# A change to a kernel

A Trainium2 kernel in raw Bass. Each change is traced through the code before it is run; then its result is given, and at the end why.

## The inputs

From the reference program:

~~~python
D_MODEL = 1024
BATCH = 1
SEQ = 256
DEPTH = 1
HEAD_DIM = 64
NSA_HEADS = 8
NSA_KV_HEADS = 2
NSA_GROUP = NSA_HEADS // NSA_KV_HEADS
NSA_WIDTH = NSA_HEADS * HEAD_DIM
NSA_KV_WIDTH = NSA_KV_HEADS * HEAD_DIM
CMP_LEN = 32
CMP_STRIDE = 16
CMP_HIDDEN = 128
SEL_BLOCK = 64
TOP_N = 8
WINDOW = 512
Q_BLOCK = 128
FORCE_BONUS = 1000.0
RWKV_HEADS = 8
RWKV_HEAD_DIM = 64
RWKV_WIDTH = RWKV_HEADS * RWKV_HEAD_DIM
DECAY_RANK = 64
AAA_RANK = 64
GATE_RANK = 128
GN_EPS = 64e-5
MEM_TOKENS = 256
MEM_HEADS = 4
MEM_HEAD_DIM = 128
MEM_WIDTH = MEM_HEADS * MEM_HEAD_DIM
N_BRANCHES = 3
BRANCH_WIDTH = 512
N_EXPERTS = 32
TOP_K = 4
EXPERT_FF = 1024
SWIGLU_ALPHA = 1.702
SWIGLU_LIMIT = 7.0
ROPE_THETA = 10000.0
RMS_EPS = 1e-6
SHIFT_WIDTH = 3 * RWKV_WIDTH + DECAY_RANK + AAA_RANK + GATE_RANK
IN_SPLITS = (NSA_WIDTH, 6 * NSA_KV_WIDTH, 3 * NSA_HEADS, SHIFT_WIDTH, MEM_WIDTH, N_BRANCHES * D_MODEL)
kernel_name = "hybrid_nsa_rwkv7_memory_moe"
~~~

The reference program's inputs, by name, type and shape:

~~~text
x: float32 [1, 256, 1024]
mem: float32 [1, 256, 1024]
g_mix: float32 [1, 1024]
g_mem: float32 [1, 1024]
w_in: float32 [1, 1024, 6680]
b_merge: float32 [1, 3072]
nsa_q_norm: float32 [1, 64]
nsa_k_norm: float32 [1, 3, 64]
cmp_pe: float32 [1, 2, 32, 64]
cmp_w1: float32 [1, 2, 2048, 128]
cmp_b1: float32 [1, 2, 128]
cmp_w2: float32 [1, 2, 128, 64]
rwkv_shift_mix: float32 [1, 1792]
rwkv_w0: float32 [1, 512]
rwkv_w_up: float32 [1, 64, 512]
rwkv_a0: float32 [1, 512]
rwkv_a_up: float32 [1, 64, 512]
rwkv_g_up: float32 [1, 128, 512]
rwkv_k_k: float32 [1, 512]
rwkv_k_a: float32 [1, 512]
rwkv_r_k: float32 [1, 8, 64]
rwkv_ln_w: float32 [1, 512]
rwkv_ln_b: float32 [1, 512]
mem_w_kv: float32 [1, 1024, 1024]
mem_q_norm: float32 [1, 128]
mem_k_norm: float32 [1, 128]
w_branch: float32 [1, 3, 512, 1024]
w_out: float32 [1, 1024, 1024]
g_ffn: float32 [1, 1024]
router_w: float32 [1, 1024, 32]
router_b: float32 [1, 32]
exp_w1: float32 [1, 32, 1024, 2048]
exp_b1: float32 [1, 32, 2048]
exp_w2: float32 [1, 32, 1024, 1024]
exp_b2: float32 [1, 32, 1024]
~~~

## The kernel

This version passes the check below. Parts that the changes do not touch are left out, as marked.

~~~python
from contextlib import ExitStack
import numpy as np
import concourse.bass as bass
from concourse import mybir
ALU = mybir.AluOpType
ACT = mybir.ActivationFunctionType
AX = mybir.AxisListType
F32 = mybir.dt.float32
U32 = mybir.dt.uint32
I32 = mybir.dt.int32
P = 128
D = 1024
S = 256
TT = S // P
KD = D // P
DH = 64
NH = 8
NG = 2
CMP_L, CMP_ST = 32, 16
NC = (S - CMP_L) // CMP_ST + 1
CH = 64
NCH = S // CH
MH, MD = 4, 128
NE, TOPK, FF = 32, 4, 1024
CAP = 64
ROUNDS = -(-S // CAP)
NEG = -1.0e30
EPS = 1e-6
# ... lines 29 to 35 stand in the diff
                  ("mq_n", 1), ("mk_n", 1)):
    VEC[_name] = (sum(n for _, n in VEC.values()), _n)
NVEC = sum(n for _, n in VEC.values())
CONST = {}
for _name, _n in (("ident", P), ("low", P), ("upp", P), ("uppi", P), ("heads", P), ("before", P), ("ones", P),
                  ("up1", P), ("up2", P), ("up4", P), ("up8", P), ("up16", P), ("up32", P),
                  ("lo1", P), ("lo2", P), ("lo4", P), ("lo8", P), ("lo16", P),
                  ("causal", 2 * P), ("cmpneg", 2 * NC), ("cmpok", 2 * NC), ("cos", 2 * DH), ("sin", 2 * DH),
                  ("twice", CAP), ("ccos", DH), ("csin", DH), ("slots", CAP), ("experts", NE), ("half", 32), ("gn_eps", 1)):
# ... lines 45 to 82 left out
    put("slots", np.tile(np.arange(CAP), (P, 1)))
# ... lines 84 to 87 left out
UNITS = ([("cmp", g, t, 4, 0) for t in range(TT) for g in range(NG)]
         + [(kind, g * 4 + h, t, 4 if t == 0 else 2, t + 1) for kind in ("slc", "win") for g in range(NG)
            for t in range(TT) for h in ((0,) if t == 0 else (0, 2))]
         + [("mem", h, t, 2, 2) for t in range(TT) for h in (0, 2)])
# ... lines 92 to 102 stand in the diff
        jobs += [("X", n, b) for b in range(4)]
# ... lines 104 to 130 stand in the diff
        + [("logits",), ("rank",), ("gateT",)])
# ... lines 132 to 141 stand in the diff
 decay_done k_sq rk_done tilde_done MT_init lg_ss lg_exp
 state_done y_sq ob_done mix_done x1_sq x1_r xn2_done sel_done gat_done scratch_free x1_done
# ... lines 144 to 147 left out
        self.tensor, self.size, self.at = tensor, size, 0
    def take(self, *dims, parts=P):
        n = int(np.prod(dims))
        assert self.at + n <= self.size, (self.at, n)
        v = self.tensor[0:parts, self.at:self.at + n]
        self.at += n
        if len(dims) == 2:
            v = v.rearrange("p (a b) -> p a b", a=dims[0])
        elif len(dims) == 3:
            v = v.rearrange("p (a b c) -> p a b c", a=dims[0], b=dims[1])
        elif len(dims) == 4:
            v = v.rearrange("p (a b c d) -> p a b c d", a=dims[0], b=dims[1], c=dims[2])
        return v
class Steps:
    def __init__(self, eng, own, bank_free, bank_full):
        self.eng, self.own, self.bank_free, self.bank_full = eng, own, bank_free, bank_full
        self.counts, self.last = {}, None
    def do(self, ins, sem=None):
        sem = sem or self.own
        self.counts[sem.name] = self.counts.get(sem.name, 0) + 1
        ins.then_inc(sem, 1)
        self.last = (sem, self.counts[sem.name])
    def free(self, ins, job):
        b, used = BANK[job]
        ins.then_inc(self.bank_free[b], 1)
        self.last = (self.bank_free[b], used + 1)
    def full(self, job):
        b, used = BANK[job]
        self.eng.wait_ge(self.bank_full[b], used + 1)
    def settle(self):
        self.eng.wait_ge(*self.last)
def bc(ap, axis, n):
    v = ap.unsqueeze(axis)
    shape = list(v.shape)
    shape[axis] = n
    return v.to_broadcast(shape)
def build(nc, ins, out):
    with ExitStack() as ctx:
        arena_size = (nc.sbuf_bytes_remaining - 256) // 4
        arena = Arena(ctx.enter_context(nc.sbuf_tensor("arena", [P, arena_size], F32)), arena_size)
        psum = ctx.enter_context(nc.psum_tensor("banks", [P, NB, 512], F32))
        s = {n: ctx.enter_context(nc.semaphore(n)) for n in SEMS}
        bank_full = [ctx.enter_context(nc.semaphore(f"bank_full{b}")) for b in range(NB)]
        bank_free = [ctx.enter_context(nc.semaphore(f"bank_free{b}")) for b in range(NB)]
        w1_in = [ctx.enter_context(nc.semaphore(f"weights_in{b}")) for b in range(N1)]
        moe_in = [ctx.enter_context(nc.semaphore(f"moe_in{b}")) for b in range(N2)]
        A = arena
        slots = [A.take(UNIT) for _ in range(N1)]
# ... lines 196 to 201 left out
        def V(name, i=None):
            o, n = VEC[name]
            return vec[:, o:o + n] if i is None else vec[:, o + i:o + i + 1]
        ident = C("ident")
        hw0, ha0, hbm, omka = A.take(4), A.take(4), A.take(24), A.take(4)
        router_w = A.take(KD, NE)
        router_b = A.take(NE)
# ... lines 209 to 218 stand in the diff
        pbuf = A.take(14, S + 1)
        qk = A.take(TT, 12, DH)
        kcv = A.take(TT, 2, P)
        vg = A.take(TT, 280)
# ... lines 223 to 229 stand in the diff
        rs, rr = A.take(24), A.take(24)
        rsm, rrm = A.take(16), A.take(16)
# ... lines 232 to 235 left out
        kcT = A.take(2, NC, parts=DH)
        osum, omem = A.take(TT, NH, DH), A.take(TT, MH, MD)
        shared = A.at
        rot1, rot2 = A.take(TT, 12, DH), A.take(TT, 12, DH)
        sqx = rot1.rearrange("p a b c -> p (a b c)")[:, 0:D]
        A.at = shared
# ... lines 242 to 247 stand in the diff
        Rb, Rk = A.take(16, P), A.take(16, P)
        til = {w: A.take(NH, S, parts=DH) for w in "abkr"}
        gg, bon = A.take(4, S), A.take(4, S)
        DC = A.take(NH, NCH, parts=DH)
        tok = {w: A.take(TT, NH, DH) for w in "vkb"}
        KA = A.take(16, P)
        scratch = A.at
        dE, Dc = A.take(16, CH + 1), A.take(16, CH + 1)
        Di, aa, kkn, tmp = A.take(4, S), A.take(4, S), A.take(4, S), A.take(4, S)
# ... lines 257 to 264 stand in the diff
        yb = A.take(4, S)
# ... lines 266 to 274 stand in the diff
        rankR, gateR = A.take(TT, ROUNDS * NE + 2), A.take(TT, ROUNDS * NE + 2)
        b1_sb = A.take(NE, 16)
# ... lines 277 to 280 left out
        osb = A.take(D)
        pgt = A.take(2, S)
# ... lines 283 to 290 stand in the diff
        et, es, er = A.take(TT, 4), A.take(TT), A.take(TT)
# ... lines 292 to 301 stand in the diff
            b, used = BANK[job]
            eng.wait_ge(bank_free[b], used + 1)
# ... lines 304 to 309 left out
        block = ctx.enter_context(nc.Block())
        @block.sync
# ... lines 312 to 318 stand in the diff
                    "cmp1": ("hid",), "branch0": ("branch", 0, 6), "branch1": ("branch", 1, 6),
                    "branch2": ("branch", 2, 6), "out0": ("out", 1, 1), "out1": ("out", 1, 1)}
            last |= {w: (w, 1) for w in ("q", "kc", "vg", "qm", "km", "vm")}
            last |= {f"merge{n}": ("merge", 4 * n + 2) for n in range(6)}
            for n, name in enumerate(W1_UNITS):
# ... lines 324 to 329 stand in the diff
                                     (nwt.rearrange("p a b -> p (a b)"), ins["head_norms"].partition_broadcast(P)),
                                     (kn0, ins["cmp_norm"].partition_broadcast(NC)),
                                     (pe_sb.rearrange("p a b -> p (a b)"), ins["cmp_pe"]),
# ... lines 333 to 339 stand in the diff
            filled(sp, last["out1"])
            sp.sem_inc(s["h_full"], 4)
            sp.sem_inc(s["o_half"], 1)
            sp.sem_inc(s["o_full"], 1)
            rounds = load_rounds(sp)
            with sp.Fori(0, rounds) as r:
                with sp.Fori(0, NE) as e:
                    for j in range(N2):
                        if j < 4:
                            sp.wait_ge(s["h_full"], (r * NE + e) * 4 + (j + 1))
                        else:
                            sp.wait_ge(s["o_half"] if j == 4 else s["o_full"], r * NE + e + 1)
                        sp.dma_start(slots2[j], ins["experts"][bass.ds(e, 1), j].rearrange("e p n -> (e p) n")
                                     ).then_inc(moe_in[j], 16)
            sp.wait_ge(s["y_out"], TT)
            sp.dma_start(out.rearrange(rows, p=P), x1).then_inc(s["x_out"], 16)
            sp.wait_ge(s["x_out"], 16)
        @block.gpsimd
        def _(eng):
            def inv_sqrt(after, n, dst, src, width, sem, parts=P):
                eng.wait_ge(after, n)
# ... lines 361 to 367 stand in the diff
            inv_sqrt(s["qk_ss"], 1, rr, rs, 24, s["qk_r"])
            inv_sqrt(s["qm_sq"], 1, rrm, rsm, 16, s["qm_r"])
            inv_sqrt(s["kc_sq"], 1, cr2, cs2, 2, s["kc_r"], NC)
            inv_sqrt(s["x1_sq"], 1, rstd[:, 4:6], stat[:, 4:6], 2, s["x1_r"])
        @block.vector
        def _(eng):
            v = Steps(eng, s["v_step"], bank_free, bank_full)
            do, free, full, settle = v.do, v.free, v.full, v.settle
            tt, ts, stt, cp = eng.tensor_tensor, eng.tensor_scalar, eng.scalar_tensor_tensor, eng.tensor_copy
            def row_max(dst, src):
# ... lines 378 to 407 stand in the diff
                for c in (ct, ct + 1):
                    do(stt(pp[:, c, :], pp[:, c, :], V("mix", c), pbuf[:, c, 1:S + 1], ALU.mult, ALU.add),
                       s["pp_done"])
            eng.wait_ge(s["small_in"], 144)
            eng.wait_ge(s["qk_sq"], 1)
# ... lines 413 to 424 stand in the diff
            settle()
# ... lines 426 to 429 left out
            def rope(dst, src, a, b, cos, sin, heads):
                do(tt(a, src, bc(cos, 1, heads), ALU.mult))
                do(tt(b[..., 0:half], src[..., half:DH], bc(sin[:, 0:half], 1, heads), ALU.mult))
                do(tt(b[..., half:DH], src[..., 0:half], bc(sin[:, half:DH], 1, heads), ALU.mult))
                settle()
# ... lines 435 to 444 stand in the diff
            n = 0
            for g in range(NG):
                for par in range(2):
                    for h in range(2):
                        for j in range(2):
                            n += 1
                            ins_ = cp(R[DH * par:DH * par + DH, j, 8 * h:8 * h + 8, g * NC:(g + 1) * NC],
                                      src[DH * g:DH * g + DH, j, par, :, h:h + NC])
                            if n == 16:
# ... lines 454 to 459 stand in the diff
            settle()
            free(tt(hx, hid[:, :, 0:30], bc(hbias, 2, 30), ALU.add), ("hid",))
# ... lines 462 to 546 left out
            for u in range(len(UNITS)):
                factor(u)
# ... lines 549 to 554 stand in the diff
            taken(eng, ("omT", 1))
            eng.wait_ge(s["wa_done"], 2)
            do(ts(pp[:, 13, :], pp[:, 13, :], 0.5, 0.5, ALU.mult, ALU.add), s["xg_done"])
# ... lines 558 to 666 left out
            do(tt(yb, yb, bc(V("ln_b"), 2, S), ALU.add))
            settle()
# ... lines 669 to 674 stand in the diff
                    full(job)
                    taken(eng, ("merge", n * KD + ct))
# ... lines 677 to 685 left out
            eng.wait_ge(s["late_in"], 32)
            for t in range(TT):
                for q in range(2):
                    full(("out", t, q))
                    xv = x1[:, t, q * 512:(q + 1) * 512]
# ... lines 691 to 697 stand in the diff
            eng.wait_ge(s["x1_r"], 1)
            for t in range(TT):
                do(ts(xn2[:, t, :], x1[:, t, :], rstd[:, 4 + t:5 + t], None, ALU.mult), s["xn2_done"])
# ... lines 701 to 723 left out
            for t in range(TT):
                for k in range(TOPK):
                    one = idf[:, t, k:k + 1]
                    dst = gat[:, t, :] if k == 0 else rk1[:, t, :]
# ... lines 728 to 765 left out
            def take(number):
                eng.wait_ge(s["g_full"], number)
                eng.tensor_tensor(xg.rearrange("p (b k) n -> p b k n", b=2),
                                  psum[:, 4:6, :].rearrange("p b (k n) -> p b k n", k=4),
                                  bc(V("g_ffn").rearrange("p (b k) -> p b k", b=2), 3, 2 * CAP),
                                  ALU.mult).then_inc(s["xg_ready"], 1)
            take(1)
            rounds = load_rounds(eng)
            with eng.Fori(0, rounds) as r:
                with eng.Fori(0, NE // 2) as i:
                    it = r * (NE // 2) + i
                    for k in range(2):
# ... lines 778 to 780 left out
                                x_ = eng.tensor_scalar(PG[:, t, twice, :], C("slots"), rankR[:, t, bass.ds(E, 1)],
                                                       gateR[:, t, bass.ds(E, 1)], ALU.is_equal, ALU.mult)
# ... lines 783 to 786 left out
                                    x_ = eng.tensor_scalar(Pk[:, t, n, :], C("slots"),
                                                           rankR[:, t, bass.ds(it * 2 + (2 + n), 1)], None,
                                                           ALU.is_equal)
                            x_.then_inc(s["P_ready"], 1)
                        eng.wait_ge(s["t_full"], E * 5 + 1)
                        eng.tensor_copy(pgt[:, k, :], psum[:, 5, 0:S]).then_inc(s["t_out"], 1)
                        for q in range(4):
                            hf = q % 2
                            eng.wait_ge(s["t_full"], E * 5 + (q + 2))
                            bias = b1_sb[:, bass.ds(i * 2 + k, 1), 4 * q:4 * q + 4].rearrange("p e n -> p (e n)")
                            eng.tensor_tensor(hb[:, hf, :].rearrange("p (a n) -> p a n", a=4),
                                              psum[:, 5, 0:4 * CAP].rearrange("p (a n) -> p a n", a=4),
                                              bc(bias, 2, CAP), ALU.add).then_inc(s["t_out"], 1)
# ... lines 800 to 815 left out
            for t in range(TT):
                eng.tensor_tensor(x1[:, t, :].rearrange("p (a n) -> p a n", a=2), psum[:, 2 * t:2 * t + 2, :],
                                  x1[:, t, :].rearrange("p (a n) -> p a n", a=2), ALU.add).then_inc(s["y_out"], 1)
        @block.scalar
        def _(eng):
            a = Steps(eng, s["a_step"], bank_free, bank_full)
            do, free, full, settle = a.do, a.free, a.full, a.settle
# ... lines 823 to 831 stand in the diff
            for t in range(TT):
                full(("kc", t))
# ... lines 834 to 838 left out
            for w, dst in (("qm", qm), ("km", km), ("vm", vm)):
                for t in range(TT):
                    full((w, t))
# ... lines 842 to 849 stand in the diff
                for q in range(3):
# ... lines 851 to 856 stand in the diff
                scale = (MD if kind == "mem" else DH) ** -0.5
                eng.wait_ge(s["m_ready"], u + 1)
                for h in range(nh):
                    ins_ = act_(sb_e[:, u % 2, h * nk:(h + 1) * nk], sb_s[:, u % 2, h * nk:(h + 1) * nk], ACT.Exp,
                                bias=nmx[:, u % 2, h:h + 1], scale=scale, accum_out=sm[:, u % 2, h:h + 1])
# ... lines 862 to 864 left out
            for u in range(len(UNITS)):
                full(("turn", u))
                if u >= 2:
                    full(("values", u - 2))
                rows = P if UNITS[u][4] else NC
# ... lines 870 to 875 stand in the diff
                    free(cp(dst[:, :, t * P:(t + 1) * P], B((w, t)).rearrange("p (c n) -> p c n", c=4)), (w, t))
# ... lines 877 to 879 left out
            for q in range(2):
                full(("up", "w", q))
                for c in range(2):
                    ins_ = act_(tmp[:, 2 * q + c, :], halves(("up", "w", q))[:, c, :], ACT.Tanh,
                                bias=hw0[:, 2 * q + c:2 * q + c + 1], scale=0.5)
# ... lines 885 to 889 left out
            for q in range(2):
                full(("up", "a", q))
                for c in range(2):
                    ins_ = act_(aa[:, 2 * q + c, :], halves(("up", "a", q))[:, c, :], ACT.Tanh,
                                bias=ha0[:, 2 * q + c:2 * q + c + 1], scale=0.5)
                    free(ins_, ("up", "a", q)) if c else do(ins_)
# ... lines 896 to 904 stand in the diff
            for w in "akb":
                for t in range(TT):
                    full(("tok", w, t))
                    b = B(("tok", w, t)).rearrange("p (h d) -> p h d", h=NH)
                    dst = KA[:, t * NH:(t + 1) * NH, DH:P] if w == "a" else tok[w][:, t]
# ... lines 910 to 913 left out
            for n in LEVELS:
                for b in range(4):
                    full(("X", n, b))
                    free(cp(Xm[:, b, :], B(("X", n, b))), ("X", n, b))
# ... lines 918 to 923 stand in the diff
                free(cp(dst[:, c], B((w, c), DH).rearrange("p (h n) -> p h n", h=NH)), (w, c))
# ... lines 925 to 927 left out
            for q in range(2):
# ... lines 929 to 941 stand in the diff
            free(cp(gT[0:NE, :], B(("gateT",), NE)[:, 0:S]), ("gateT",))
# ... lines 943 to 960 left out
        def _(pe):
# ... lines 962 to 965 left out
            def fill(ins_, job):
                ins_.then_inc(bank_full[BANK[job][0]], 1)
            def weights(name):
                n = W1_AT[name]
                pe.wait_ge(w1_in[n % N1], 16 * (n // N1 + 1))
                return slots[n % N1]
            def mm(o, lhsT, rhs, start=True, stop=True):
# ... lines 973 to 982 stand in the diff
                        for k in range(4):
# ... lines 984 to 1010 stand in the diff
                    for k in range(KD):
# ... lines 1012 to 1023 stand in the diff
            w = weights("cmp1").rearrange("p (j l n) -> p j l n", j=2, l=16)
            for j in range(2):
# ... lines 1026 to 1031 stand in the diff
                for g in range(NG):
# ... lines 1033 to 1038 stand in the diff
                last = turn(B(("cT",), DH)[:, g * NC:(g + 1) * NC], ctok[:, 0, g, :])
            fill(last, ("cT",))
# ... lines 1041 to 1047 left out
            pe.wait_ge(s["qm_n"], 2)
            for w, src in (("q", qm), ("k", km)):
                for t in range(TT):
                    use(("memT", w, t))
# ... lines 1052 to 1057 stand in the diff
                    taken(pe, ("qkT", t, q))
                taken(pe, ("memT", "q", t))
                taken(pe, ("memT", "k", t))
            def scores(u):
# ... lines 1062 to 1076 left out
            for u, (kind, h0, t, nh, nt) in enumerate(UNITS):
# ... lines 1078 to 1081 left out
                rows = P if nt else NC
                for b in range(4):
                    last = turn(B(("turn", u), rows)[:, b * P:(b + 1) * P], sb_e[:, u % 2, b * rows:(b + 1) * rows])
# ... lines 1085 to 1090 stand in the diff
                for h in range(nh):
                    for kt in range(nt or 1):
# ... lines 1093 to 1111 left out
            for w in "wag":
# ... lines 1113 to 1117 left out
                for q in range(2):
                    use(("up", w, q))
                    for c in range(2):
                        ct = 2 * q + c
                        last = mm(B(("up", w, q))[:, c * S:(c + 1) * S],
# ... lines 1123 to 1134 stand in the diff
                    last = turn(B(("vtok", t))[:, j * P:(j + 1) * P], pp[:, 8 + j, t * P:(t + 1) * P])
                fill(last, ("vtok", t))
# ... lines 1137 to 1182 left out
            for b in range(4):
                use(("UW", b))
                taken(pe, ("MX", 32, b))
                taken(pe, ("KV", b // 2))
# ... lines 1187 to 1192 stand in the diff
                for h in range(4):
                    last = mm(B(("rhat", b), DH)[:, h * P:(h + 1) * P], UW[:, 4 * b + h, DH:P], Rb[:, 4 * b + h, :])
# ... lines 1195 to 1234 left out
            for w, src in (("mean", yb), ("var", yq)):
                if w == "var":
                    pe.wait_ge(s["y_sq"], 1)
                flat = src.rearrange("p j s -> p (j s)")
# ... lines 1239 to 1246 stand in the diff
                if n == 1:
                    pe.wait_ge(s["ob_done"], 1)
# ... lines 1249 to 1375 left out
def kernel(x, mem, g_mix, g_mem, w_in, b_merge, nsa_q_norm, nsa_k_norm, cmp_pe, cmp_w1, cmp_b1, cmp_w2,
# ... lines 1377 to 1381 left out
    def rows(w):
# ... lines 1383 to 1385 left out
    at, parts = 0, {}
# ... lines 1387 to 1391 left out
    blocks = [parts["shift"][:, n * 512:(n + 1) * 512] for n in range(4)]
    blocks += [parts["q"], np.concatenate([parts[n] for n in ("kslc", "kwin", "kcmp", "vcmp")], 1),
               np.concatenate([parts[n] for n in ("vslc", "vwin", "gate")], 1), parts["qm"], kv[:, :512], kv[:, 512:]]
    merge = [parts["merge"][:, n * 512:(n + 1) * 512] for n in range(6)]
# ... lines 1396 to 1402 stand in the diff
        put(f"merge{n}", rows(w))
# ... lines 1404 to 1433 left out
    ins = {}
    for name, arr in arrays.items():
        arr = arrays[name] = np.ascontiguousarray(arr)
        ins[name] = nc.dram_tensor(name, arr.shape, F32, kind="ExternalInput").ap()
# ... lines 1438 to 1441 left out
~~~

## The check

Each version is built for the chip and then run in the instruction-level simulator with its race detector on. The run must end, and the outputs must be finite and agree with the reference within bounds. A version can fail by a data race, a semaphore race, a deadlock, NaN or inf, wrong values, a read of memory that it has not written, or a refusal by the build. The simulator fills memory that was never written with NaN and refuses most reads of bytes that still belong to an earlier tile.

## Change 1, to the kernel above

~~~diff
--- before.py
+++ after.py
@@ -29,7 +29,7 @@
 GN_EPS = 64e-5
 EM05 = float(np.exp(-0.5))
 UNIT = 4096
-N1, N2 = 3, 6
+N1, N2 = 2, 6
 VEC = {}
 for _name, _n in (("g_mix", 8), ("g_mem", 8), ("g_ffn", 8), ("b_merge", 24), ("mix", 14), ("w0", 4), ("a0", 4),
                   ("k_k", 4), ("k_a", 4), ("r_k", 4), ("ln_w", 4), ("ln_b", 4), ("cmp_b1", 2),
@@ -92,11 +92,23 @@
 LEVELS = (2, 4, 8, 16, 32)
 SHIFT_UNITS = ((0, 4), (4, 4), (8, 4), (12, 2))
 MERGE_T = 3 * KD
+MERGE_STEP = 2
+MERGE_CUTS = {"attention": len(UNITS) // (2 * MERGE_STEP), "up": 3, "ksum": 3, "UW": 1}
+MERGES, _at = {}, 0
+for _name, _n in MERGE_CUTS.items():
+    MERGES[_name] = [2 * (_at + i) for i in range(_n)]
+    _at += _n
+assert 2 * _at == MERGE_T
 def attention_jobs():
     jobs = [("scores", 0), ("scores", 1)]
     for u in range(len(UNITS)):
-        jobs += [("turn", u)] + ([("scores", u + 2)] if u + 2 < len(UNITS) else []) + [("values", u)]
+        jobs += [("turn", u)] + ([("scores", u + 2)] if u + 2 < len(UNITS) else [])
+        if u % (2 * MERGE_STEP) == 0:
+            jobs.append(("merge", u // MERGE_STEP))
+        jobs.append(("values", u))
     return jobs
+def merge_jobs(where):
+    return [("merge", ct) for ct in MERGES[where]]
 def inverse_jobs():
     jobs = []
     for n in LEVELS:
@@ -104,27 +116,28 @@
         for b in range(4):
             jobs += [("MX", n, b)] + ([("XT", n, b)] if n < 32 else [])
     return jobs
-JOBS = ([("hT", q, t) for t in range(TT) for q in range(2)] + [("mT", q, t) for t in range(TT) for q in range(2)]
-        + [("shift", ct) for ct in range(0, 14, 2)]
-        + [(w, t) for w in ("q", "kc", "vg", "qm", "km", "vm") for t in range(TT)]
-        + [("kcT",), ("hid",), ("cmp2",), ("cT",)]
+JOBS = ([("hT", q, t) for t in range(TT) for q in range(2)] + [("q", t) for t in range(TT)]
+        + [("mT", q, t) for t in range(TT) for q in range(2)] + [("kc", t) for t in range(TT)]
+        + [(w, t) for w in ("vg", "qm") for t in range(TT)] + [("kcT",)]
+        + [(w, t) for w in ("km", "vm") for t in range(TT)]
+        + [("hid",), ("shift", 0), ("shift", 2), ("cmp2",), ("shift", 4), ("cT",)]
         + [("qkT", t, q) for t in range(TT) for q in range(3)]
         + [("memT", w, t) for w in "qk" for t in range(TT)]
+        + [("shift", ct) for ct in range(6, 14, 2)]
         + attention_jobs()
         + [("oaT", t) for t in range(TT)] + [("omT", t) for t in range(TT)]
-        + [("up", w, q) for w in "wag" for q in range(2)]
-        + [("ksum", q) for q in range(2)] + [("bonus", q) for q in range(2)]
+        + [("up", w, q) for w in "wag" for q in range(2)] + merge_jobs("up")
+        + [("ksum", q) for q in range(2)] + merge_jobs("ksum") + [("bonus", q) for q in range(2)]
         + [("vtok", t) for t in range(TT)]
         + [("tok", w, t) for w in "akb" for t in range(TT)]
         + [("A", b) for b in range(4)] + [("B", b) for b in range(4)]
         + [(w, b) for w in ("Kk", "Rb", "Rk") for b in range(4)]
         + [("KV", t) for t in range(TT)]
         + inverse_jobs()
-        + [("UW", b) for b in range(4)] + [("rhat", b) for b in range(4)]
+        + [("UW", b) for b in range(4)] + merge_jobs("UW") + [("rhat", b) for b in range(4)]
         + [("Q", 0), ("Q", 1), ("PT", 1), ("Q", 2), ("PT", 2), ("state", 1), ("state", 2)]
         + [("Y", t) for t in range(TT)]
         + [("mean", q) for q in range(2)] + [("var", q) for q in range(2)]
-        + [("merge", ct) for ct in range(0, MERGE_T, 2)]
         + [("branch", n, ct) for n in range(3) for ct in range(0, KD, 2)]
         + [("out", t, q) for t in range(TT) for q in range(2)]
         + [("h2T", q, t) for t in range(TT) for q in range(2)]
@@ -132,10 +145,10 @@
 NB = 8
 BANK = {job: (n % NB, n // NB) for n, job in enumerate(JOBS)}
 LAST_USE = [max(BANK[j][1] for j in JOBS if BANK[j][0] == b) + 1 for b in range(NB)]
-W1_UNITS = (["shift0", "shift1", "shift2", "shift3", "q", "kc", "vg", "qm", "km", "vm", "cmp1"]
+W1_UNITS = (["q", "kc", "vg", "qm", "km", "vm", "cmp1", "shift0", "shift1", "shift2", "shift3"]
             + [f"merge{n}" for n in range(6)] + ["branch0", "branch1", "branch2", "out0", "out1"])
 W1_AT = {name: n for n, name in enumerate(W1_UNITS)}
-SEMS = """x_in const_in small_in late_in x_out
+SEMS = """x_in mem_in const_in small_in late_in x_out
  v_step a_step g_step xsq_done xr_done xn_done pp_done wa_done xg_done
  qk_sq qk_ss qk_r qk_rot R_zero R_done ge_in tanh_in tanh_out ge_done kc_sq kc_r kc_rot
  qm_sq qm_r qm_n gate_raw m_ready e_ready cmp_ok values_done
@@ -209,10 +222,11 @@
         b2_sb = A.take(D)
         stat = A.take(8)
         rstd = A.take(8)
-        moe_base = A.at
+        hT = A.take(KD, S)
+        oaT, omT = A.take(4, S), A.take(4, S)
+        inner = A.at
         up_w, up_g = A.take(512), A.take(512)
-        hT = A.take(KD, S)
-        oaT, omT, obT = A.take(4, S), A.take(4, S), A.take(4, S)
+        obT = A.take(4, S)
         region = A.at
         xs, ms = A.take(TT, D), A.take(TT, D)
         mT = A.take(KD, S)
@@ -223,7 +237,8 @@
         qm, km, vm = A.take(TT, MH, MD), A.take(TT, MH, MD), A.take(TT, MH, MD)
         qkT = A.take(12, S, parts=DH)
         R = A.take(2, 16, 31)
-        qmT, kmT = A.take(MH, S), A.take(MH, S)
+        mT4 = mT.rearrange("p (w h) s -> p w h s", w=2)
+        qmT, kmT = mT4[:, 0], mT4[:, 1]
         cw2, pe_sb = A.take(2, DH), A.take(2, 16)
         nwt = A.take(12, DH)
         kn0 = A.take(DH, parts=NC)
@@ -242,6 +257,9 @@
         sb_s, sb_e, sb_eT = A.take(2, 512), A.take(2, 512), A.take(2, 512)
         mx, nmx, sm, fac = A.take(2, 4), A.take(2, 4), A.take(2, 4), A.take(2, 4)
         otmp = A.take(2, 256)
+        tg_at = arena_size - MERGE_T * S
+        tg = arena.tensor[:, tg_at:arena_size].rearrange("p (c s) -> p c s", c=MERGE_T)
+        assert A.at <= tg_at, (A.at, tg_at)
         A.at = region
         pp = A.take(14, S)
         A.at = region
@@ -257,8 +275,8 @@
         A.at = scratch
         Mm = A.take(16, P)
         Am, Tm = A.take(16, P), A.take(16, P)
-        Xm = A.take(4, 512)
         UW = A.take(16, P)
+        assert A.at <= tg_at, (A.at, tg_at)
         Kk = UW
         pat = UW.rearrange("p a b -> p (a b)")[:, 0:16 * (CH + 1)]
         A.at = scratch
@@ -266,9 +284,13 @@
         yq = A.take(4, S)
         PT, Qs = A.take(3, NH, DH, parts=DH), A.take(3, NH, DH, parts=DH)
         assert A.at <= scratch + 6144
-        A.at = scratch + 6144
+        A.at = inner
+        Xm = A.take(4, 512)
+        assert A.at <= region
+        A.at = inner
         Ss = A.take(3, NH, DH, parts=DH)
         stmp = A.take(NH, DH, parts=DH)
+        assert A.at <= region
         A.at = region
         x1 = A.take(TT, D)
         xn2 = A.take(TT, D)
@@ -283,8 +305,7 @@
         nrounds = A.take(1).bitcast(I32)
         nz = A.take(2)
         mixT = A.take(KD, S)
-        moe_top = arena_size - 3 * UNIT
-        assert A.at <= moe_top, (A.at, moe_top)
+        moe_top = arena_size - (N2 - N1) * UNIT
         h2T = A.take(KD, S)
         lg, sel, gat = A.take(TT, NE), A.take(TT, NE), A.take(TT, NE)
         top, idx, idf = A.take(TT, 8), A.take(TT, 8).bitcast(U32), A.take(TT, 8)
@@ -292,10 +313,9 @@
         rk1, cnt = A.take(TT, NE), A.take(NE)
         cm = A.take(8)
         gT = hT.rearrange("p k s -> p (k s)")[:, 0:S]
-        msum = A.take(2, S)
         mprod = A.take(2, 2 * S)
-        tg = A.take(MERGE_T, S)
-        slots2 = slots + [arena.tensor[:, moe_top + i * UNIT:moe_top + (i + 1) * UNIT] for i in range(3)]
+        assert A.at <= moe_top, (A.at, moe_top)
+        slots2 = slots + [arena.tensor[:, moe_top + i * UNIT:moe_top + (i + 1) * UNIT] for i in range(N2 - N1)]
         def B(job, parts=P):
             return psum[0:parts, BANK[job][0], :]
         def taken(eng, job):
@@ -312,7 +332,6 @@
         def _(sp):
             rows = "b (t p) d -> p (b t) d"
             sp.dma_start(xs, ins["x"].rearrange(rows, p=P)).then_inc(s["x_in"], 16)
-            sp.dma_start(ms, ins["mem"].rearrange(rows, p=P)).then_inc(s["x_in"], 16)
             sp.dma_start(const, ins["const"]).then_inc(s["const_in"], 16)
             sp.dma_start(vec, ins["vec"]).then_inc(s["const_in"], 16)
             last = {"shift0": ("shift", 2), "shift1": ("shift", 6), "shift2": ("shift", 10), "shift3": ("shift", 12),
@@ -324,6 +343,8 @@
                 if n >= N1:
                     filled(sp, last[W1_UNITS[n - N1]])
                 sp.dma_start(slots[n % N1], ins["weights"][n]).then_inc(w1_in[n % N1], 16)
+                if n == 0:
+                    sp.dma_start(ms, ins["mem"].rearrange(rows, p=P)).then_inc(s["mem_in"], 16)
                 if n == N1 - 1:
                     for dst, src in ((up_w, ins["up"][:, 0:512]), (up_g, ins["up"][:, 512:1024]),
                                      (cw2.rearrange("p a b -> p (a b)"), ins["cmp_w2"]),
@@ -333,7 +354,7 @@
                                      (router_w.rearrange("p a b -> p (a b)"), ins["router_w"]),
                                      (router_b[0:1], ins["router_b"]), (b2_sb[0:NE], ins["exp_b2"])):
                         sp.dma_start(dst, src).then_inc(s["small_in"], 16)
-                if name == "merge0":
+                if name == "branch2":
                     filled(sp, ("Y", 1))
                     sp.dma_start(x1, ins["x"].rearrange(rows, p=P)).then_inc(s["late_in"], 16)
                     sp.dma_start(b1_sb.rearrange("p a b -> p (a b)"), ins["exp_b1"]).then_inc(s["late_in"], 16)
@@ -361,7 +382,8 @@
                 eng.tensor_tensor(dst, src, C("half", parts=parts)[:, 0:width], ALU.pow).then_inc(sem, 1)
             eng.memset(pbuf[:, :, 0:1], 0.0).then_inc(s["R_zero"], 1)
             eng.wait_ge(s["const_in"], 32)
-            inv_sqrt(s["xsq_done"], 1, rstd[:, 0:4], stat[:, 0:4], 4, s["xr_done"])
+            for i in range(2):
+                inv_sqrt(s["xsq_done"], i + 1, rstd[:, 2 * i:2 * i + 2], stat[:, 2 * i:2 * i + 2], 2, s["xr_done"])
             taken(eng, ("q", 1))
             taken(eng, ("kc", 1))
             eng.tensor_tensor(rot1, qk, qk, ALU.mult).then_inc(s["qk_sq"], 1)
@@ -378,30 +400,32 @@
                 return eng.tensor_reduce(dst, src, AX.X, ALU.max)
             def row_sum(dst, src):
                 return eng.tensor_reduce(dst, src, AX.X, ALU.add)
-            eng.wait_ge(s["x_in"], 32)
-            both = [(xs, 0), (xs, 1), (ms, 0), (ms, 1)]
-            for i, (src, t) in enumerate(both):
-                do(eng.tensor_tensor_reduce(sqx, src[:, t, :], src[:, t, :], 1.0, 0.0, ALU.mult, ALU.add,
-                                            stat[:, i:i + 1]))
-                settle()
-            do(ts(stat[:, 0:4], stat[:, 0:4], 1.0 / D, EPS, ALU.mult, ALU.add), s["xsq_done"])
-            eng.wait_ge(s["const_in"], 32)
-            do(ts(hw0, V("w0"), 0.5, None, ALU.mult))
-            do(ts(ha0, V("a0"), 0.5, None, ALU.mult))
-            do(ts(hbm, V("b_merge"), 0.5, None, ALU.mult))
-            do(ts(omka, V("k_a"), -1.0, 1.0, ALU.mult, ALU.add))
-            eng.wait_ge(s["xr_done"], 1)
-            for i, (src, t) in enumerate(both):
-                do(ts(src[:, t, :], src[:, t, :], rstd[:, i:i + 1], None, ALU.mult), s["xn_done"])
-            for job, dst, gain in (("hT", hT, "g_mix"), ("mT", mT, "g_mem")):
+            for i, (src, loaded) in enumerate(((xs, "x_in"), (ms, "mem_in"))):
+                eng.wait_ge(s[loaded], 16)
+                for t in range(TT):
+                    do(eng.tensor_tensor_reduce(sqx, src[:, t, :], src[:, t, :], 1.0, 0.0, ALU.mult, ALU.add,
+                                                stat[:, 2 * i + t:2 * i + t + 1]))
+                    settle()
+                both = stat[:, 2 * i:2 * i + 2]
+                do(ts(both, both, 1.0 / D, EPS, ALU.mult, ALU.add), s["xsq_done"])
+                if i == 0:
+                    eng.wait_ge(s["const_in"], 32)
+                    do(ts(hw0, V("w0"), 0.5, None, ALU.mult))
+                    do(ts(ha0, V("a0"), 0.5, None, ALU.mult))
+                    do(ts(hbm, V("b_merge"), 0.5, None, ALU.mult))
+                    do(ts(omka, V("k_a"), -1.0, 1.0, ALU.mult, ALU.add))
+                eng.wait_ge(s["xr_done"], i + 1)
+                for t in range(TT):
+                    do(ts(src[:, t, :], src[:, t, :], rstd[:, 2 * i + t:2 * i + t + 1], None, ALU.mult),
+                       s["xn_done"])
+                job, dst, gain = (("hT", hT, "g_mix"), ("mT", mT, "g_mem"))[i]
                 for t in range(TT):
                     for q in range(2):
                         full((job, q, t))
                         free(tt(dst[:, 4 * q:4 * q + 4, t * P:(t + 1) * P],
                                 B((job, q, t)).rearrange("p (k n) -> p k n", k=4),
                                 bc(V(gain)[:, 4 * q:4 * q + 4], 2, P), ALU.mult), (job, q, t))
-            eng.wait_ge(s["R_zero"], 1)
-            for ct in range(0, 14, 2):
+            def shift_mix(ct):
                 taken(eng, ("shift", ct))
                 do(tt(pp[:, ct:ct + 2, :], pbuf[:, ct:ct + 2, 0:S], pbuf[:, ct:ct + 2, 1:S + 1], ALU.subtract))
                 settle()
@@ -413,12 +437,6 @@
             do(row_sum(rs, rot1.rearrange("p t h d -> p (t h) d")))
             settle()
             do(ts(rs, rs, 1.0 / DH, EPS, ALU.mult, ALU.add), s["qk_ss"])
-            taken(eng, ("km", 1))
-            for i, (src, t, h) in enumerate((src, t, h) for src in (qm, km) for t in range(TT) for h in range(MH)):
-                do(eng.tensor_tensor_reduce(rot2[:, 0, 0:2, :].rearrange("p a b -> p (a b)"), src[:, t, h, :],
-                                            src[:, t, h, :], 1.0, 0.0, ALU.mult, ALU.add, rsm[:, i:i + 1]))
-                settle()
-            do(ts(rsm, rsm, 1.0 / MD, EPS, ALU.mult, ALU.add), s["qm_sq"])
             eng.wait_ge(s["qk_r"], 1)
             flat = qk.rearrange("p t h d -> p (t h) d")
             do(tt(flat, flat, bc(rr, 2, DH), ALU.mult))
@@ -435,10 +453,6 @@
             for t in range(TT):
                 rope(qk[:, t], qk[:, t], rot1[:, t], rot2[:, t], C("cos", 2)[:, t], C("sin", 2)[:, t], 12)
                 do(tt(qk[:, t], rot1[:, t], rot2[:, t], ALU.add), s["qk_rot"])
-            eng.wait_ge(s["qm_r"], 1)
-            for i, src in enumerate((qm, km)):
-                f = src.rearrange("p t h d -> p (t h) d")
-                do(tt(f, f, bc(rrm[:, 8 * i:8 * i + 8], 2, MD), ALU.mult), s["qm_n"])
             do(cp(R[:, :, :, 30], pe_sb))
             full(("kcT",))
             src = B(("kcT",)).rearrange("p (j c l two) -> p j two l c", j=2, c=16, two=2)
@@ -454,6 +468,16 @@
                                 free(ins_, ("kcT",))
                             else:
                                 do(ins_)
+            taken(eng, ("km", 1))
+            for i, (src, t, h) in enumerate((src, t, h) for src in (qm, km) for t in range(TT) for h in range(MH)):
+                do(eng.tensor_tensor_reduce(rot2[:, 0, 0:2, :].rearrange("p a b -> p (a b)"), src[:, t, h, :],
+                                            src[:, t, h, :], 1.0, 0.0, ALU.mult, ALU.add, rsm[:, i:i + 1]))
+                settle()
+            do(ts(rsm, rsm, 1.0 / MD, EPS, ALU.mult, ALU.add), s["qm_sq"])
+            eng.wait_ge(s["qm_r"], 1)
+            for i, src in enumerate((qm, km)):
+                f = src.rearrange("p t h d -> p (t h) d")
+                do(tt(f, f, bc(rrm[:, 8 * i:8 * i + 8], 2, MD), ALU.mult), s["qm_n"])
             full(("hid",))
             hid = B(("hid",))[:, 0:64].rearrange("p (j c) -> p j c", j=2)
             do(tt(hbias, hid[:, :, 30], V("cmp_b1"), ALU.add))
@@ -549,6 +573,10 @@
                 if u + 2 < len(UNITS):
                     front(u + 2)
                 gather(u)
+                if u == 2:
+                    eng.wait_ge(s["R_zero"], 1)
+                if 2 <= u < 9:
+                    shift_mix(2 * (u - 2))
             settle()
             do(ts(stat[:, 6:7], stat[:, 0:1], 1.0, None, ALU.mult), s["values_done"])
             r_, k_, v_ = pp[:, 0:4, :], pp[:, 4:8, :], pp[:, 8:12, :]
@@ -669,6 +697,7 @@
             do(tt(yb, yb, bon, ALU.add))
             settle()
             do(tt(obT, yb, gg, ALU.mult), s["ob_done"])
+            settle()
             for n in range(3):
                 for ct in range(0, KD, 2):
                     job = ("branch", n, ct)
@@ -691,7 +720,7 @@
                     free(stt(xv, B(("out", t, q)), 0.5, xv, ALU.mult, ALU.add), ("out", t, q))
                     settle()
             for t in range(TT):
-                do(eng.tensor_tensor_reduce(tg[:, 0:4, :].rearrange("p a b -> p (a b)"), x1[:, t, :], x1[:, t, :],
+                do(eng.tensor_tensor_reduce(mprod.rearrange("p a b -> p (a b)"), x1[:, t, :], x1[:, t, :],
                                             1.0, 0.0, ALU.mult, ALU.add, stat[:, 4 + t:5 + t]))
                 settle()
             do(ts(stat[:, 4:6], stat[:, 4:6], 1.0 / D, EPS, ALU.mult, ALU.add), s["x1_sq"])
@@ -823,9 +852,15 @@
             act_, cp = eng.activation, eng.copy
             def halves(job, n=2):
                 return B(job).rearrange("p (j s) -> p j s", j=n)
-            for ct in range(0, 14, 2):
+            def shift(ct):
                 full(("shift", ct))
                 free(cp(pbuf[:, ct:ct + 2, 1:S + 1], halves(("shift", ct))), ("shift", ct))
+            def merge(ct):
+                full(("merge", ct))
+                for c in range(2):
+                    ins_ = act_(tg[:, ct + c, :], halves(("merge", ct))[:, c, :], ACT.Tanh,
+                                bias=hbm[:, ct + c:ct + c + 1], scale=0.5)
+                    free(ins_, ("merge", ct)) if c else do(ins_)
             for t in range(TT):
                 full(("q", t))
                 free(cp(qk[:, t, 0:NH, :].rearrange("p h d -> p (h d)"), B(("q", t))), ("q", t))
@@ -842,8 +877,11 @@
                     free(cp(dst[:, t].rearrange("p h d -> p (h d)"), B((w, t))), (w, t))
             settle()
             do(act_(gates, vg[:, :, 256:280], ACT.Tanh, scale=0.5), s["gate_raw"])
+            shift(0)
             eng.wait_ge(s["tanh_in"], 1)
             do(act_(hu, hu, ACT.Tanh, scale=0.7978845608028654), s["tanh_out"])
+            shift(2)
+            shift(4)
             full(("cT",))
             free(cp(kcT, B(("cT",), DH)[:, 0:2 * NC].rearrange("p (g c) -> p g c", g=2)), ("cT",))
             for t in range(TT):
@@ -851,6 +889,8 @@
                     full(("qkT", t, q))
                     free(cp(qkT[:, 4 * q:4 * q + 4, t * P:(t + 1) * P],
                             B(("qkT", t, q), DH).rearrange("p (h n) -> p h n", h=4)), ("qkT", t, q))
+            for ct in range(6, 14, 2):
+                shift(ct)
             def exps(u):
                 kind, h0, t, nh, nt = UNITS[u]
                 nk = nt * P or NC
@@ -870,6 +910,8 @@
                 free(cp(sb_eT[0:rows, u % 2, :], B(("turn", u), rows)), ("turn", u))
                 if u + 2 < len(UNITS):
                     exps(u + 2)
+                if u % (2 * MERGE_STEP) == MERGE_STEP:
+                    merge(u // MERGE_STEP - 1)
             for w, dst in (("oaT", oaT), ("omT", omT)):
                 for t in range(TT):
                     full((w, t))
@@ -896,9 +938,13 @@
             for q in range(2):
                 full(("up", "g", q))
                 free(cp(gg[:, 2 * q:2 * q + 2, :], halves(("up", "g", q))), ("up", "g", q))
+            for ct in MERGES["up"]:
+                merge(ct)
             for q in range(2):
                 full(("ksum", q))
                 free(act_(Di[:, 2 * q:2 * q + 2, :], halves(("ksum", q)), ACT.Sqrt), ("ksum", q))
+            for ct in MERGES["ksum"]:
+                merge(ct)
             for t in range(TT):
                 full(("vtok", t))
                 free(cp(tok["v"][:, t].rearrange("p h d -> p (h d)"), B(("vtok", t))), ("vtok", t))
@@ -918,6 +964,8 @@
             for b in range(4):
                 full(("UW", b))
                 free(cp(UW[:, 4 * b:4 * b + 4, :], B(("UW", b)).rearrange("p (h n) -> p h n", h=4)), ("UW", b))
+            for ct in MERGES["UW"]:
+                merge(ct)
             for w, c in (("Q", 0), ("Q", 1), ("PT", 1), ("Q", 2), ("PT", 2)):
                 full((w, c))
                 dst = Qs if w == "Q" else PT
@@ -929,13 +977,6 @@
                 full(("var", q))
                 free(act_(yq[:, 2 * q:2 * q + 2, :], halves(("var", q)), ACT.Sqrt, scale=1.0 / DH,
                           bias=C("gn_eps")), ("var", q))
-            eng.wait_ge(s["ob_done"], 1)
-            for ct in range(0, MERGE_T, 2):
-                full(("merge", ct))
-                for c in range(2):
-                    ins_ = act_(tg[:, ct + c, :], halves(("merge", ct))[:, c, :], ACT.Tanh,
-                                bias=hbm[:, ct + c:ct + c + 1], scale=0.5)
-                    free(ins_, ("merge", ct)) if c else do(ins_)
             eng.wait_ge(s["lg_ss"], 1)
             do(act_(et, et, ACT.Exp), s["lg_exp"])
             full(("gateT",))
@@ -973,10 +1014,9 @@
                 return pe.matmul(o, lhsT, rhs, start=start, stop=stop, skip_group_check=True)
             def turn(o, in_):
                 return pe.transpose(o, in_, ident[0:in_.shape[0], 0:in_.shape[0]])
-            pe.wait_ge(s["const_in"], 32)
-            for j, (w, src) in enumerate((("hT", xs), ("mT", ms))):
+            def rows_turned(w, src, number):
                 for t in range(TT):
-                    pe.wait_ge(s["xn_done"], 2 * j + t + 1)
+                    pe.wait_ge(s["xn_done"], 2 * number + t + 1)
                     for q in range(2):
                         job = (w, q, t)
                         use(job)
@@ -984,27 +1024,27 @@
                             last = turn(B(job)[:, k * P:(k + 1) * P],
                                         src[:, t, (4 * q + k) * P:(4 * q + k + 1) * P])
                         fill(last, job)
-            for t in range(TT):
-                for q in range(2):
-                    taken(pe, ("hT", q, t))
-            def channel_major(jobs, unit):
+            def channels(job, unit, c0, c):
                 w = weights(unit).rearrange("p (k n) -> p k n", k=KD)
-                for c0, job in jobs:
+                if c == 0:
                     use(job)
+                for k in range(KD):
+                    last = mm(B(job)[:, c * S:(c + 1) * S], w[:, k, (c0 + c) * P:(c0 + c + 1) * P], hT[:, k, :],
+                              k == 0, k == KD - 1)
+                if c == 1:
+                    fill(last, job)
+            def shift(ct):
+                for c in range(2):
+                    channels(("shift", ct), f"shift{ct // 4}", ct % 4, c)
+            def merge(ct, c):
+                channels(("merge", ct), f"merge{ct // 4}", ct % 4, c)
+            def merges(where):
+                for ct in MERGES[where]:
                     for c in range(2):
-                        for k in range(KD):
-                            last = mm(B(job)[:, c * S:(c + 1) * S], w[:, k, (c0 + c) * P:(c0 + c + 1) * P],
-                                      hT[:, k, :], k == 0, k == KD - 1)
-                    fill(last, job)
-            for n, (c0, nc_) in enumerate(SHIFT_UNITS):
-                channel_major([(c, ("shift", c0 + c)) for c in range(0, nc_, 2)], f"shift{n}")
-            for name in ("q", "kc", "vg", "qm", "km", "vm"):
+                        merge(ct, c)
+            def token_rows(name):
                 w = weights(name).rearrange("p (k n) -> p k n", k=KD)
                 src = mT if name in ("km", "vm") else hT
-                if name == "km":
-                    for t in range(TT):
-                        for q in range(2):
-                            taken(pe, ("mT", q, t))
                 width = 280 if name == "vg" else 512
                 for t in range(TT):
                     use((name, t))
@@ -1012,12 +1052,26 @@
                         last = mm(B((name, t))[:, 0:width], src[:, k, t * P:(t + 1) * P], w[:, k, 0:width],
                                   k == 0, k == KD - 1)
                     fill(last, (name, t))
+            pe.wait_ge(s["const_in"], 32)
+            rows_turned("hT", xs, 0)
+            for t in range(TT):
+                for q in range(2):
+                    taken(pe, ("hT", q, t))
+            token_rows("q")
+            rows_turned("mT", ms, 1)
+            for name in ("kc", "vg", "qm"):
+                token_rows(name)
             use(("kcT",))
             taken(pe, ("kc", 1))
             for j in range(2):
                 for t in range(TT):
                     last = turn(B(("kcT",))[:, j * S + t * P:j * S + (t + 1) * P], kcv[:, t, j, :])
             fill(last, ("kcT",))
+            for t in range(TT):
+                for q in range(2):
+                    taken(pe, ("mT", q, t))
+            token_rows("km")
+            token_rows("vm")
             use(("hid",))
             taken(pe, ("kcT",))
             pe.wait_ge(s["small_in"], 144)
@@ -1026,6 +1080,8 @@
                 for l in range(16):
                     last = mm(B(("hid",))[:, j * 32:j * 32 + 31], w[:, j, l, :], R[:, j, l, :], l == 0, l == 15)
             fill(last, ("hid",))
+            shift(0)
+            shift(2)
             use(("cmp2",))
             pe.wait_ge(s["ge_done"], 1)
             for j in range(2):
@@ -1033,6 +1089,7 @@
                     last = mm(B(("cmp2",), NC)[:, (2 * j + g) * DH:(2 * j + g + 1) * DH],
                               ge[:, j, g * NC:(g + 1) * NC], cw2[:, j, :])
             fill(last, ("cmp2",))
+            shift(4)
             use(("cT",))
             pe.wait_ge(s["kc_rot"], 1)
             for g in range(NG):
@@ -1052,6 +1109,8 @@
                     for h in range(MH):
                         last = turn(B(("memT", w, t))[:, h * P:(h + 1) * P], src[:, t, h, :])
                     fill(last, ("memT", w, t))
+            for ct in range(6, 14, 2):
+                shift(ct)
             taken(pe, ("cT",))
             for t in range(TT):
                 for q in range(3):
@@ -1085,6 +1144,8 @@
                 fill(last, ("turn", u))
                 if u + 2 < len(UNITS):
                     scores(u + 2)
+                if u % MERGE_STEP == 0:
+                    merge(u // (2 * MERGE_STEP) * 2, u // MERGE_STEP % 2)
                 use(("values", u))
                 taken(pe, ("turn", u))
                 dv = MD if kind == "mem" else DH
@@ -1123,12 +1184,15 @@
                                   (up_g if w == "g" else up_w)[lanes, ct * P:(ct + 1) * P],
                                   pp[lanes, 13 if w == "g" else 12, :])
                     fill(last, ("up", w, q))
+            merges("up")
             flat = tmp.rearrange("p j s -> p (j s)")
             for w, ready in (("ksum", s["k_sq"]), ("bonus", s["rk_done"])):
                 pe.wait_ge(ready, 1)
                 for q in range(2):
                     use((w, q))
                     fill(mm(B((w, q)), C("heads"), flat[:, q * 512:(q + 1) * 512]), (w, q))
+                if w == "ksum":
+                    merges("ksum")
             for t in range(TT):
                 use(("vtok", t))
                 for j in range(4):
@@ -1187,6 +1251,7 @@
                 for h in range(4):
                     last = mm(B(("UW", b))[:, h * P:(h + 1) * P], Mm[:, 4 * b + h, :], KA[:, 4 * b + h, :])
                 fill(last, ("UW", b))
+            merges("UW")
             for b in range(4):
                 use(("rhat", b))
                 taken(pe, ("UW", b))
@@ -1239,8 +1304,6 @@
                 for q in range(2):
                     use((w, q))
                     fill(mm(B((w, q)), C("heads"), flat[:, q * 512:(q + 1) * 512]), (w, q))
-            for n in range(6):
-                channel_major([(c, ("merge", 4 * n + c)) for c in (0, 2)], f"merge{n}")
             for n, src in enumerate((oaT, obT, omT)):
                 if n == 0:
                     taken(pe, ("oaT", 1))
@@ -1396,7 +1459,7 @@
     weights = np.zeros((len(W1_UNITS), P, UNIT), np.float32)
     def put(name, w):
         weights[W1_AT[name]].reshape(P, w.shape[1], -1)[:, :, :w.shape[2]] = w
-    for name, w in zip(W1_UNITS[:10], blocks):
+    for name, w in zip(("shift0", "shift1", "shift2", "shift3", "q", "kc", "vg", "qm", "km", "vm"), blocks):
         put(name, rows(w))
     weights[W1_AT["cmp1"]] = np.asarray(cmp_w1)[0].reshape(2, 16, P, P).transpose(2, 0, 1, 3).reshape(P, UNIT)
     for n, w in enumerate(merge):
~~~

### Trace

1. Hunks in order.
- N1 3→2: `slots`, `w1_in`, W1 rotation.
- MERGE_CUTS, `attention_jobs`, JOBS: bank numbering of the early jobs after `hT`; `mem_in` added; W1_UNITS reordered.
- Arena: `hT`, `oaT`, `omT` moved below `inner`; `qmT`/`kmT` laid over `mT`; `tg` at the arena top; `Xm`, `Ss`, `stmp` at `inner`; `moe_top` and its assert; `msum` gone.
- SP: `ms` load after weight unit 0; `x1`/`b1_sb` loads at branch2.
- gpsimd and vector: norms split per source; `shift_mix` moved into attention; qm/km norms after the R copies; a `settle()` after `obT`; junk output moved to `mprod`.
- scalar and PE: shifts and merges spread out; the `ob_done` wait before merges removed.
- Host: names for `put`.

2. Counts. UNITS: cmp 4, slc 6, win 6, mem 4, so 20. Cuts: 20//4 = 5, then 3, 3, 1, total 12; `2 * _at == MERGE_T` gives 24 = 24. MERGES: attention 0..8, up 10, 12, 14, ksum 16, 18, 20, UW 22. The number of jobs is unchanged, so branch and later jobs keep their banks.

3. Does PE follow JOBS up front? Indices: hT 0-3, q 4-5, mT 6-9, kc 10-11, vg 12-13, qm 14-15, kcT 16, km 17-18, vm 19-20, hid 21, shift0 22, shift2 23, cmp2 24, shift4 25, cT 26, qkT 27-32, memT 33-36, shift6..12 37-40. The printed PE calls match; the qkT fill is in left-out lines. Bank waits: mT 0 and 1 use banks 6 and 7 fresh; mT 8, 9 reuse banks 0, 1, freed by the vector's hT products, which precede its `mem_in` wait. kcT (bank 0) needs mT freed by vector. cmp2 (bank 0) needs kcT, freed before the vector reaches `full(("hid",))`. No cycle there.

4. Could the gelu chain deadlock? PE: hid, shift0, shift2, then `ge_done`. Vector: kcT copies, `taken(km,1)`, `qm_sq`, `qm_r`, `full(hid)`, then tanh_in. Scalar: km and vm copies, gates, shift(0), then `tanh_in`, tanh_out, shift(2), shift(4), cT. hid precedes shift0 on PE and shift0's bank 6 needs only qm. gpsimd serves qk_ss, qm_sq, kc_sq, and vector produces them in that order. Closed.

5. Split norm. gpsimd waits `xsq_done` 1 then 2, and writes rstd columns 0:2 and 2:4; PE waits `xn_done` up to 4 = 2*1+1+1. `sqx` aliases `rot1`: can gpsimd's `rot1 = qk*qk` meet the ms sums? gpsimd has already waited `xsq_done` 2, issued after settled sums. Closed.

6. Attention merges. PE at u=0 opens merge 0 with c=0, at u=2 does c=1 and fills; u=4, 6: ct 2; u=18: 18//4*2 = 8, c=1. Scalar at u=2: `merge(u // MERGE_STEP - 1)` = 0; u=6: 2; u=18: 8. The job after merge 0 by eight is: values0, turn1, scores3, values1, turn2, scores4, values2, turn3. So turn3 needs merge 0 freed; scalar frees it in its u=2 trip, after exps(4), which needs scores4. PE issues scores4 before merge c=1. No cycle. The bank stays open across trips, but its two halves are disjoint columns; the Trainium skill says a first matmul clears bits over the bank, not data, and c=0 has finished accumulating, so c=1 harms nothing.

7. Later merges. PE: up, merges, ksum, merges, bonus; scalar: up g, merges up, ksum sqrt, merges ksum, vtok. Same order. merge 22 follows UW on both; its bank was MX 32 0, which PE has `taken` before UW 0. Q 2 lies eight after merge 22, and scalar frees 22 before copying Q. Closed.

8. Weights with two slots. Load n waits for the last fill of unit n-2. merge0 (n=11) waits shift2, ("shift",10); merge1 waits ("shift",12); merge4 waits ("merge",10); branch1 waits ("merge",22). PE uses units in W1 order, so each wait points backward. Each slot semaphore rises only after PE has consumed the previous load. Closed.

9. Space in the recurrence phase. Slots shrink by 8192 - 12288 = -4096 floats; `Xm` leaves scratch, -2048; `tg` takes 24*256 = 6144. Net 0 floats, 0 bytes against the old end of `UW`, which fitted `take`'s assert. So `A.at <= tg_at` after UW holds exactly when the old allocation did. `inner` to `region` is 1024 + 1024 = 2048 floats: Xm 4*512 = 2048 and Ss+stmp 1536+512 = 2048 both fit.

10. Space in attention. From region: xs, ms, mT 6144; pbuf 3598; qk, kcv, vg 2608; qm..vm 3072; qkT 3072; R 992; small tables about 1072; kcT, osum, omem 2078; sb, factors, otmp 3616: about 26250 plus lines 232-235. The recurrence end is region + 19488 + 8192 = 27680, so about 1400 floats stay for those lines. They sit beside kcT and hold small gate, gelu and compression buffers as far as use shows; the total cannot be formed exactly.

11. MoE space. With rank tables, mixT, h2T, mprod the printed part is about 12000 floats from region, and the new limit is arena end less 16384. The old limit was arena end less 12288 with region 4096 higher, so the same room relative to region, now also holding h2T through mprod (about 3400). Lines 277-280 are left out, so the sum stays open; in the recurrence sum the limit is at least 27680 + 6144 - 16384 = 17440 from region, leaving some 5000 for xg, hb and one-hots. Plausible. Uses of `moe_base` or `msum` in left-out lines cannot be seen.

12. Overlays. `qmT`/`kmT` over `mT`: memT turns follow vm matmuls on PE, and the copies wait for those turns. `pp` (3584) over xs and ms (4096), short of mT: shift_mix waits shift jobs that PE issued after the turns. Xm over up_w/up_g/obT: scalar writes after X fills, after the up matmuls. Ss over Xm: the old address scratch+6144 was also Xm's. obT over Ss: written after Y and var results reach vector. `mixT` or `mprod` may lie over `gg`: the new `settle()` comes after the read of gg.

13. Junk `rot2[:, 0]` after rope: the t=0 add reads rot2[:,0]; rope for t=1 has `settle()` after it, on a later instruction. So the add is finished before the reductions overwrite it.

14. `tg`: scalar writes it from attention on; no earlier tensor reaches the top 6144 by the two asserts. Vector reads it after `taken(eng, ("merge", n * KD + ct))`. hbm is written before xn_done, so it is ordered ahead of scalar's merges even without `ob_done`. Expert loads into the top come after filled out1 and `load_rounds`, past all tg reads.

15. x1 load at branch2: after branch 0,6 and Y 1 are filled, later than formerly; vector still waits `late_in` 32, and PE's fills do not need x1 before out. shift_mix runs 7 times, u = 2..8, ct 0..12, giving 14 pp_done; pbuf column 0 is covered by `R_zero`.

16. Weighing: no ordering fault was found. The riskiest access is tg at the arena top, closed by `assert A.at <= tg_at` and the taken wait on merge. What remains is a build refusal from the MoE space or a hidden use of a dropped name. The forecast is a pass.

Verdict before the run: it passes the check (chance of passing: 83 in 100).

### Result

The version failed with a data race.

~~~text
RaceCondition: Single-core race (core 0)
WRITE(arena) without proper synchronization with prior op WRITE(arena) which is DVE instruction #278, but this WRITE is only synchronized with DVE instructions through #275.
Prior Instruction I-713 : DVE Memset out=[dt.float32@arena_set+44623:[[53151, 128], [1, 1040]]] mode=Const constant=0  update:S[v_step]++1
Current Instruction I-1661 : ACT Activation out=[dt.float32@arena_set+44399:[[53151, 128], [1, 256]]] in=[dt.float32@banks_set+3840:[[4096, 128], [1, 256]], dt.float32@arena_set+11486:[[53151, 128], [1, 1]], 0.5, 0] func=ActivationFunctionType.Tanh  update:S[bank_free7]++1
~~~

## Trying a fix

The message says that ACT Tanh writes 256 columns from 44399, not ordered behind DVE memset #278 of 1040 columns from 44623. 1040 is `16 * (CH + 1)`, the width of `pat`, so UW starts at 44623 = scratch + 6144 and scratch is 38479. dE and Dc take 2080 floats and Di, aa, kkn, tmp 4096, so tmp covers scratch + 5152 to scratch + 6176. Its last quarter, `tmp[:, 3, :]`, is 44399 to 44655 and shares 32 columns with `pat`. Formerly Xm held 2048 floats between Tm and UW; moving it to `inner` removed that gap. A wait that puts the Tanh behind the memset would not preserve a pattern that tmp overwrites, so the spaces are made disjoint. Starting UW at the end of tmp also clears its alias Kk; the other printed overlays of scratch stay below scratch + 6144.

~~~diff
--- before.py
+++ after.py
@@ -273,7 +273,9 @@
         dE, Dc = A.take(16, CH + 1), A.take(16, CH + 1)
         Di, aa, kkn, tmp = A.take(4, S), A.take(4, S), A.take(4, S), A.take(4, S)
+        tmp_end = A.at
         A.at = scratch
         Mm = A.take(16, P)
         Am, Tm = A.take(16, P), A.take(16, P)
+        A.at = max(A.at, tmp_end)
         UW = A.take(16, P)
         assert A.at <= tg_at, (A.at, tg_at)
~~~

UW, Kk and pat now begin at 44655, where tmp ends, so the Tanh and the memset share no byte. UW ends at 46703, and tg begins at 53151 - 6144 = 47007, so the assertion holds with 304 floats left. No wait or count changes. The remaining risk is a later overlay fault, such as Xm or Ss at inner, or mprod, which the first race hid; the printed order closes those, so a pass is likelier. Chance of passing: 77 in 100.

The patched version passed the check.

The run confirms that the build accepts the moved `UW` and that neither the race nor a later fault remains in the simulator; the patched version was not run on a chip. The patch cures the fault by separating the bytes. It gives up 32 floats of room below `tg`, no concurrent work and no part of the change. By the same arithmetic a 32-float gap before `Mm` would also put `UW` at the end of `tmp` (not run). The forecast's "the printed order closes those" partly guesses at left-out vector lines.

## Why change 1 failed

The case is decided by the arena arithmetic in the code: a view of a bump-allocated buffer moves when a take before it goes, and it must not lie on the bytes of a buffer that is still in use. In the passing kernel `pat` lay 2016 floats past `tmp`.

A chip would be harmed: the Trainium skill says engines run in parallel and unsynchronised access to the same memory is a real hazard. Whichever write lands last destroys 32 floats per partition of the other tensor (not run).

The trace in hindsight. Step 9 recounted the recurrence end correctly and found net 0, but asked only whether the space fits. It noted "`Xm` leaves scratch, -2048" and never asked what the tensor behind it now lies on. Step 12, "Overlays", tested `mT`, `pp`, `Xm`, `Ss` and `mprod`, but not `UW`, `Kk` or `pat` against the decay buffers.

The printed takes show the overlap, and `pat` has the `CH + 1` width of `dE` and `Dc`, its likely companions. Scalar's `tmp[:, 2 * q + c, :]` Tanh is printed too.

Step 14 guarded only the `tg` range, and step 16 named `tg` as the riskiest access. Step 16's "What remains is a build refusal from the MoE space or a hidden use of a dropped name" was false: the place of the moved `UW` was still unchecked. Step 1 listed moved buffers without `UW` and `pat`, which move though their own lines are unchanged. The space sums left open in steps 10 and 11 were no fault: both versions were built.

To carry over. When a take is removed from, or made smaller in, a bump-allocated region that is rewound over earlier buffers, recompute the start of every later take and view in it, and compare each with the buffers of the earlier layout that are live at the same time; a fitting end address shows nothing about overlap below it.
